# A change to a kernel

A Trainium2 kernel in raw Bass. Each change is traced through the code before it is run; then its result is given, and at the end why.

## The inputs

From the reference program:

~~~python
D_MODEL = 1024
BATCH = 1
SEQ = 1024
DEPTH = 1
DEC_BATCH = 8
DEC_SEQ = 8
PAST_LEN = 8192
PAGE_SIZE = 128
POOL_WINDOWS = (2, 4, 8, 16)
POOL_GROUPS = len(POOL_WINDOWS)
POOL_GROUP_DIM = D_MODEL // 8
POOL_WIDTH = POOL_GROUPS * POOL_GROUP_DIM
POOL_HIST = max(POOL_WINDOWS) - 1
ML_HEADS = 4
ML_WIDTH = D_MODEL
ML_HEAD_DIM = ML_WIDTH // ML_HEADS
ML_CHUNK = 64
M_INIT = -1e30
D_FF = ((8 * D_MODEL + 3 * 256 - 1) // (3 * 256)) * 256
EPS = 1e-6
IN_WIDTHS = (POOL_WIDTH, ML_WIDTH, ML_WIDTH, ML_WIDTH, ML_WIDTH, ML_HEADS, ML_HEADS, D_MODEL, D_MODEL)
N_IN = sum(IN_WIDTHS)
IN_SPLITS = tuple(sum(IN_WIDTHS[:i + 1]) for i in range(len(IN_WIDTHS) - 1))
kernel_name = "hybrid_pool_mlstm_adaln_decode_step"
_drawn_inputs = setup_inputs
def setup_inputs(seed: int = 0) -> dict:
    key = jax.random.key(seed)
    ks = jax.random.split(key, 32)
    nrm = lambda i, shape, s=1.0: jax.random.normal(ks[i], shape, jnp.float32) * s
    D, H, DK = D_MODEL, ML_HEADS, ML_HEAD_DIM
    return {
        "x_prompt": nrm(0, (BATCH, SEQ, D)),
        "x_sample": nrm(1, (DEC_BATCH, DEC_SEQ, D)),
        "c_prompt": nrm(2, (BATCH, D)),
        "c_sample": nrm(3, (DEC_BATCH, D)),
        "state_pool": nrm(4, (DEPTH, DEC_BATCH, POOL_HIST, POOL_WIDTH)),
        "state_mlstm_c": nrm(5, (DEPTH, DEC_BATCH, H, DK, DK), 0.5),
        "state_mlstm_n": nrm(6, (DEPTH, DEC_BATCH, H, DK), 0.5),
        "state_mlstm_m": nrm(7, (DEPTH, DEC_BATCH, H)),
        "g_mix": 1.0 + nrm(8, (DEPTH, D), 0.02),
        "g_ffn": 1.0 + nrm(9, (DEPTH, D), 0.02),
        "g_final": 1.0 + nrm(10, (D,), 0.02),
        "w_ada": nrm(11, (DEPTH, D, 6 * D), 0.5 * D ** -0.5),
        "b_ada": nrm(12, (DEPTH, 6 * D), 0.02),
        "w_in": nrm(13, (DEPTH, D, N_IN), D ** -0.5),
        "b_igate": nrm(14, (DEPTH, H), 0.1),
        "b_fgate": jnp.linspace(3.0, 6.0, H, dtype=jnp.float32)[None, :] + nrm(15, (DEPTH, H), 0.1),
        "w_pool": nrm(16, (DEPTH, POOL_GROUPS, POOL_GROUP_DIM, POOL_GROUP_DIM), POOL_GROUP_DIM ** -0.5),
        "s_pool": 0.5 + nrm(17, (DEPTH, POOL_WIDTH), 0.1),
        "g_head": 1.0 + nrm(18, (DEPTH, ML_WIDTH), 0.02),
        "w_branch_pool": nrm(19, (DEPTH, POOL_WIDTH, D), POOL_WIDTH ** -0.5),
        "w_branch_mlstm": nrm(20, (DEPTH, ML_WIDTH, D), ML_WIDTH ** -0.5),
        "w_out": nrm(21, (DEPTH, D, D), D ** -0.5),
        "w_gate_up": nrm(22, (DEPTH, D, 2 * D_FF), D ** -0.5),
        "w_down": nrm(23, (DEPTH, D_FF, D), D_FF ** -0.5),
    }
def setup_inputs(seed=0):
    import zlib
    import numpy as np
    out = dict(_drawn_inputs(seed))
    spreads = {}
    factors = {'g_ffn': 8.0, 'g_final': 8.604, 's_pool': 3.757, 'g_head': 27.84}
    for name, (base, spread) in spreads.items():
        noise = np.random.default_rng([zlib.crc32(name.encode()), seed]).standard_normal(out[name].shape)
        drawn = base * np.exp(spread * noise) if base else spread * noise
        out[name] = __import__('jax').numpy.asarray(drawn.astype(out[name].dtype))
    for name, factor in factors.items():
        out[name] = (out[name] * factor).astype(out[name].dtype)
    return out
~~~

## The kernel

This version passes the check below. Parts that the changes do not touch are left out, as marked.

~~~python
from contextlib import ExitStack
import concourse.bass as bass
from concourse import mybir
F32 = mybir.dt.float32
F32R = mybir.dt.float32r
ALU = mybir.AluOpType
ACT = mybir.ActivationFunctionType
ds = bass.ds
P = 128
D = 1024
KT = D // P
SEQ = 1024
NB, NT = 8, 8
SMP = NB * NT
T = SEQ + SMP
TT = 9
CH = ((0, 384), (384, 768), (768, T))
GRP = 1 + NB
PW = 512
PG = PW // P
HIST = 15
H = 4
HD = 256
CK = 128
NCK = SEQ // CK
HC = H * NCK
GL = CK + NT
# ... lines 28 to 33 stand in the diff
NA = 6 * KT
V_MIX, V_FFN, V_FIN, V_HEAD, V_POOL, V_ADA = 0, 8, 16, 24, 32, 36
NV = V_ADA + NA
SH1, SC1, GT1, SH2, SC2, GT2 = (KT * j for j in range(6))
Z_U, Z_Q, Z_K, Z_V, Z_O, Z_GP, Z_GM, Z_X, Z_D = 0, 4, 12, 20, 28, 36, 44, 52, 60
GATE_COL = PW + 4 * D
U_L1, U_L2, U_BP, U_BM, U_OUT, U_FFN = 1, 29, 53, 57, 65, 73
T_SS, T_GATE, T_L1, T_L2, T_YP, T_BP, T_BM, T_OUT, T_N2, T_FFN = 8, 9, 10, 38, 62, 66, 74, 82, 90, 91
# ... lines 42 to 74 left out
def trunk(nc, x_prompt, x_sample, c_prompt, c_sample, state_pool, state_c, state_n, state_m,
# ... lines 76 to 84 left out
    top = ExitStack()
    with top:
        top.enter_context(nc.allow_non_contiguous_dma(reason="single columns of gates, stabilisers and normalisers"))
        def sem(name):
            return top.enter_context(nc.semaphore(name))
        def sb(stack, name, shape, dt=F32):
            return stack.enter_context(nc.sbuf_tensor(name, shape, dt))
        ident = sb(top, "ident", [P, P])
        ones = sb(top, "ones", [P, P])
        vec = sb(top, "vec", [P, NV])
# ... lines 95 to 97 left out
        epsc = sb(top, "epsc", [P, 1])
# ... lines 99 to 101 left out
        act_hi = sb(top, "act_hi", [P, KT, T], F32R)
        act_lo = sb(top, "act_lo", [P, KT, T], F32R)
# ... lines 104 to 122 left out
        h32 = stage
# ... lines 124 to 132 left out
        gates = sb(gtab, "gates", [8, T])
        tab = {n: sb(gtab, "tab_" + n, [HC, GL]) for n in
               ("ig", "fg", "abs", "exp", "ln", "lf", "b", "r", "cm", "g", "negg", "mt", "winter", "emt", "wend", "wend16")}
        zeros = sb(gtab, "zeros", [HC, GL])
        ngend = sb(gtab, "ngend", [HC, 2])
        rows2 = sb(gtab, "rows2", [1, 2, HC])
        mnext = sb(gtab, "mnext", [1, HC])
        mprow = sb(gtab, "mprow", [1, HC])
# ... lines 141 to 146 stand in the diff
        neggb = sb(mls, "neggb", [P, 2, H, CK])
        mask = sb(mls, "mask", [P, CK])
        cur = sb(mls, "cur", [P, 2, 5, H])
        vext = sb(mls, "vext", [P, H, E1])
        wexp = sb(mls, "wexp", [P, 2, H, CK])
        pT = sb(mls, "pT", [P, H, CK])
        kw = sb(mls, "kw", [P, H, HD])
        hs = sb(mls, "hs", [P, H, E1])
        hn = sb(mls, "hn", [P, H, E1])
        hf = sb(mls, "hf", [P, H, HD])
        sm = sb(mls, "sm", [P, 8, H])
        mls.close()
        smp = ExitStack()
        kb = sb(smp, "kb", [SMP, NB, HD])
        hsS = sb(smp, "hsS", [SMP, E1])
        oin = sb(smp, "oin", [P, 2, T])
        qkvs = sb(smp, "qkvs", [P, 2, 6, SMP])
        qm = sb(smp, "qm", [P, NB, 2, SMP])
        argS = sb(smp, "argS", [SMP, 2, SMP])
        wexpS = sb(smp, "wexpS", [SMP, 2, SMP])
        pTS = sb(smp, "pTS", [SMP, SMP])
        ks = sb(smp, "ks", [SMP, HD])
        vs = sb(smp, "vs", [SMP, E1])
        hnS = sb(smp, "hnS", [SMP, E1])
        hfS = sb(smp, "hfS", [SMP, HD])
        curD = sb(smp, "curD", [P, 2, NB])
        curC = sb(smp, "curC", [SMP, 2, 4])
        wmask = sb(smp, "wmask", [SMP, 2, NB])
# ... lines 175 to 186 stand in the diff
        dT = sb(grp, "dT", [P, 2, T])
        yp32 = sb(grp, "yp32", [P, T])
        grp.close()
        cs.append(sb(smp, "cs1", [P, NB, 2, E1]))
        smp.close()
        YP0 = KT - PG
        sq = sb(top, "sq", [P, T])
        ssq = sb(top, "ssq", [P, T])
        ffn = ExitStack()
        a_hi = sb(ffn, "a_hi", [P, 2, T], F32R)
        a_lo = sb(ffn, "a_lo", [P, 2, T], F32R)
        a32 = sb(ffn, "a32", [P, 2, T])
        sil = sb(ffn, "sil", [P, T])
# ... lines 200 to 202 left out
        dense = top.enter_context(nc.psum_tensor("dense", [P, 6, 512], F32))
        misc = top.enter_context(nc.psum_tensor("misc", [P, 2, 512], F32))
        def pair(name):
            return [sem(name + "0"), sem(name + "1")]
        consts_ready = sem("consts_ready")
        c_in = sem("c_in")
        small_in, nrow_in, ulast_in, wpool_in = sem("small_in"), sem("nrow_in"), sem("ulast_in"), sem("wpool_in")
# ... lines 210 to 216 stand in the diff
        csig_ready, silu_ready = sem("csig_ready"), sem("silu_ready")
        xsq_ready, ssq_ready, xn_ready = sem("xsq_ready"), sem("ssq_ready"), sem("xn_ready")
        std_ready, diag_ready, x_spilled = sem("std_ready"), sem("diag_ready"), sem("x_spilled")
        h32_ready, hhi_ready, h_ready = sem("h32_ready"), sem("hhi_ready"), sem("h_ready")
        dve_step, act_step, pool_step = sem("dve_step"), sem("act_step"), sem("pool_step")
        gates_ready, gates_out, gates_in = sem("gates_ready"), sem("gates_out"), sem("gates_in")
        lnterm_ready, cummax_ready, mprow_ready = sem("lnterm_ready"), sem("cummax_ready"), sem("mprow_ready")
        g_ready, gexp_ready, tables_ready = sem("g_ready"), sem("gexp_ready"), sem("tables_ready")
        tables_out, tables_in = sem("tables_out"), sem("tables_in")
        ext_in, d_out = sem("ext_in"), sem("d_out")
# ... lines 227 to 233 stand in the diff
        n_ready, nO_ready = sem("n_ready"), sem("nO_ready")
        d_in = pair("d_in")
        yphi_ready = sem("yphi_ready")
        gin_in, oin_in = pair("gin_in"), pair("oin_in")
        yml32_ready, ymlhi_ready, yml_ready = sem("yml32_ready"), sem("ymlhi_ready"), sem("yml_ready")
        m32_ready, mhi_ready, m_ready = sem("m32_ready"), sem("mhi_ready"), sem("m_ready")
        xsum_ready, x1n_ready = sem("xsum_ready"), sem("x1n_ready")
        h2f_ready, h2hi_ready, h2_ready = sem("h2f_ready"), sem("h2hi_ready"), sem("h2_ready")
        sil_ready, a32_ready, ahi_ready = sem("sil_ready"), sem("a32_ready"), sem("ahi_ready")
        x2_ready, x2sq_ready, x2sum_ready = sem("x2_ready"), sem("x2sq_ready"), sem("x2sum_ready")
        rcol_ready, xg_ready = sem("rcol_ready"), sem("xg_ready")
        ytok_act, ytok_dve, y_out = sem("ytok_act"), sem("ytok_dve"), pair("y_out")
# ... lines 246 to 248 left out
        def wait_full(eng, sems, k, i=0, per=0, inc=1):
            slot, n = turn(k, i, per)
            eng.wait_ge(sems[slot], n * inc + inc)
        def wait_free(eng, sems, k, i=0, per=0):
            slot, n = turn(k, i, per)
            if per or n:
                eng.wait_ge(sems[slot], n)
# ... lines 256 to 267 left out
        def row(ap3, k):
            return ap3[:, ds(k, 1), :].rearrange("p o t -> p (o t)")
# ... lines 270 to 276 left out
        def _(sp):
            def w_cols(w, col, n=P):
                return w[:, ds(col, n)].rearrange("(k p) n -> p k n", p=P)
            def load(n, src, i=0, per=0, kt=KT):
                wait_free(sp, raw_free, n, i, per)
                sp.dma_start(raw[:, n % 2, :].rearrange("p (k n) -> p k n", k=kt), src).then_inc(raw_in[n % 2], 16)
# ... lines 283 to 301 left out
            for s in range(2):
                sp.wait_ge(tile_free[s], KT // 2)
            sp.dma_start(z[Z_X:Z_X + KT].rearrange("k p t -> p k t"), xT[:, :, :]).then_inc(x_spilled, 16)
            sp.wait_ge(gates_ready, 2)
            sp.dma_start(gate_rows_p, gates[:, 0:SEQ]).then_inc(gates_out, 16)
            sp.dma_start(gate_rows_s, gates[:, SEQ:T]).then_inc(gates_out, 16)
# ... lines 308 to 327 left out
            for h in range(H):
                sp.dma_start(m_s[0, :, h:h + 1], tab["mt"][h * NB:(h + 1) * NB, GL - 1:GL]).then_inc(outs, 16)
            sp.dma_start(m_p[0], mnext[:, :].rearrange("p (h c) -> p h c", c=NCK)[:, :, NCK - 1]).then_inc(outs, 16)
# ... lines 331 to 356 left out
            sp.wait_ge(outs, 5 * 16)
            sp.wait_ge(d_out, 2 * PG * 16)
# ... lines 359 to 362 left out
            for j in range(2):
                l2_load(j)
            for s in range(2):
                sp.wait_ge(stage_out[s], 14 * 16)
            for c in range(2):
# ... lines 368 to 373 stand in the diff
                    if j % 3 == 1:
                        wait_full(sp, round_full, R_L2 + RPC * (j // 3) + 17, i - 1, 2 * RPC)
                        qk_load(j // 3, i * 2 + j // 3)
                        v_load(j // 3, i * 2 + j // 3)
            def bp_src(n):
                return w_bp[0][:, 256 * (n - U_BP):256 * (n - U_BP) + 256].rearrange("(k p) n -> p k n", p=P)
            for n in (U_BP, U_BP + 1):
# ... lines 381 to 388 stand in the diff
            def head_load(s, h):
                for g, zr in enumerate((Z_Q, Z_K, Z_V)):
                    sp.dma_start(qkvs[:, s, 2 * g:2 * g + 2, :],
                                 z[2 * h + zr:2 * h + zr + 2, :, SEQ:T].rearrange("j p t -> p j t")
                                 ).then_inc(head_in[s], 16)
                for b in range(NB):
                    sp.dma_start(cs[s][:, b, :, 0:HD], state_c[0, b, h].rearrange("(a p) e -> p a e", p=P)
                                 ).then_inc(head_in[s], 16)
            def head_store(s, h, b):
                for a in range(2):
                    wait_full(sp, round_free, R_SMP + RPH * h + 4 + 2 * b + a)
                sp.dma_start(c_s[0, b, h].rearrange("(a p) e -> p a e", p=P), cs[s][:, b, :, 0:HD]
                             ).then_inc(cs_out[s], 16)
            def gp_in(j):
                sp.wait_ge(stage_out[j % 2], (26 + j // 2) * 16)
                sp.dma_start(stage[:, j % 2, :], z[Z_GP + j]).then_inc(gin_in[j % 2], 16)
            def share_out(j):
# ... lines 406 to 419 stand in the diff
            wait_full(sp, round_free, R_UT + 1)
            sp.dma_start(pool_p[0, 0], urows[0:HIST, :]).then_inc(outs, 16)
            for b in range(NB):
                sp.dma_start(pool_s[0, b, HIST - NT:HIST], urows[HIST + b * NT:HIST + (b + 1) * NT, :]).then_inc(outs, 16)
            sp.dma_start(pool_s[0, :, 0:HIST - NT], state_pool[0, :, NT:HIST]).then_inc(outs, 16)
            for j in range(2):
                sp.dma_start(oin[:, j, :], z[Z_O + j]).then_inc(oin_in[j], 16)
            for h in range(H):
                load(U_BP + 2 + h, *((bp_src(U_BP + 2 + h), 0, 0, PG) if h < 2 else (w_cols(w_bm[0], P * (h - 2)),)))
# ... lines 429 to 442 left out
            for j in range(2, KT):
                sp.wait_ge(yml32_ready, j - 1)
                sp.dma_start(oin[:, j % 2, :], z[Z_O + j]).then_inc(oin_in[j % 2], 16)
                if j == 3:
                    wait_full(sp, round_free, R_NOUT)
                    sp.dma_start(n_s[0].rearrange("b h d -> (b h) d"), nout[:, :]).then_inc(outs, 16)
            def rows_in(k, src, i=0, per=0):
                wait_free(sp, tile_free, k, i, per)
                sp.dma_start(stage[:, k % 2, :], src).then_inc(gin_in[k % 2], 16)
            for s in range(2):
                sp.wait_ge(stage_out[s], 30 * 16)
            for j in range(KT):
                rows_in(T_BM + j, z[Z_GM + j])
                if j < 2:
                    sp.wait_ge(yml32_ready, KT - 1 + j)
                else:
                    sp.wait_ge(m32_ready, j - 1)
                sp.dma_start(oin[:, j % 2, :], z[Z_GP + j]).then_inc(oin_in[j % 2], 16)
# ... lines 461 to 492 left out
        def _(pool):
# ... lines 494 to 499 left out
            pool.memset(epsc[:, :], EPS).then_inc(consts_ready, 1)
# ... lines 501 to 503 left out
            for k in range(KT):
# ... lines 505 to 507 left out
                else:
                    pool.wait_ge(ssq_ready, k)
                    pool.tensor_tensor(xssq[:, :], xssq[:, :], xsq[:, k % 2, :], ALU.add).then_inc(ssq_ready, 1)
            wait_full(pool, tile_free, T_SS)
# ... lines 512 to 523 left out
            for g in range(PG):
                pool.dma_start(ext_p[:, g, HIST:HIST + SEQ], z[Z_U + g, :, 0:SEQ]).then_inc(ext_in, 16)
                pool.dma_start(ext_s[:, g, :, HIST:HIST + NT], smp3(z[Z_U + g, :, SEQ:T])).then_inc(ext_in, 16)
            pool.wait_ge(ext_in, 2 * PG * 16)
            wait_full(pool, round_free, R_COLS + 1)
            for g in range(PG):
# ... lines 530 to 549 left out
                pool.dma_start(z[Z_D + g, :, 0:SEQ], ext_p[:, g, HIST:HIST + SEQ]).then_inc(d_out, 16)
                pool.dma_start(smp3(z[Z_D + g, :, SEQ:T]), ext_s[:, g, :, HIST:HIST + NT]).then_inc(d_out, 16)
            pool.wait_ge(d_out, 2 * PG * 16)
            pool.wait_ge(tables_in, 18 * 16)
            pool.wait_ge(outs, 5 * 16)
# ... lines 555 to 557 left out
            pool.memset(vext[:, :, HD:E1], 1.0).then_inc(mls_init, 1)
            pool.memset(cst[:, :, :, :], 0.0).then_inc(mls_init, 1)
            with pool.Fori(0, NCK // 2) as i:
                for c in range(2):
                    ci = i * 2 + c
# ... lines 563 to 565 left out
                    pool.tensor_tensor(neggb[:, c, :, :], neggb[:, c, :, :],
                                       mask[:, :].unsqueeze(1).to_broadcast([P, H, CK]), ALU.add).then_inc(chunk_prep, 1)
                    pool.tensor_copy(cur[:, c, 0:4, :], colp[:, :, :].rearrange("p q (h c) -> p q h c", h=H)
                                     [:, :, :, ds(ci, 1)].rearrange("p q h o -> p q (h o)")).then_inc(chunk_prep, 1)
                    pool.tensor_copy(cur[:, c, 4, :], dec[:, 0, :].rearrange("p (h c) -> p h c", h=H)
                                     [:, :, ds(ci, 1)].rearrange("p h o -> p (h o)")).then_inc(chunk_prep, 1)
            for r in (R_UT - 2, R_UT - 1):
                wait_full(pool, round_free, r)
            pool.memset(vs[:, HD:E1], 1.0).then_inc(vs_init, 1)
# ... lines 575 to 587 left out
            with pool.Fori(0, H // 2) as i:
                for s in range(2):
# ... lines 590 to 592 left out
                    pool.tensor_tensor(argS[:, s, :], row(negg_s, h), maskS[:, :], ALU.add).then_inc(head_prep, 1)
                    pool.tensor_copy(curD[:, s, :], dec[:, 1, ds(h * NB, NB)]).then_inc(head_prep, 1)
                    pool.tensor_copy(curC[:, s, :], scol[:, :, ds(h, 1)].rearrange("p q o -> p (q o)")
                                     ).then_inc(pool_step, 1)
                    pool.wait_ge(pool_step, h + (base + 1))
                    pool.sem_inc(pool_passed, 1)
                    pool.tensor_scalar(wmask[:, s, :], blk[:, :], curC[:, s, 3:4], None, ALU.mult
                                       ).then_inc(head_prep, 1)
# ... lines 601 to 607 stand in the diff
                    for b in range(NB):
                        pool.tensor_scalar(kb[:, b, :], ks[:, :], wmask[:, s, b:b + 1], None, ALU.mult
                                           ).then_inc(head_kb, 1)
            wait_full(pool, tile_free, T_N2)
            for k in range(2, KT):
                pool.wait_ge(h2f_ready, k - 1)
                pool.tensor_tensor((sil[:, :], a32[:, 0, :])[k % 2], hmT[:, k, :], ssq[:, :], ALU.mult
                                   ).then_inc(x1n_ready, 1)
            for k in range(KT):
                pool.wait_ge(x2sq_ready, k + 1)
                s = (sq, sil)[k % 2][:, :]
                if k == 0:
                    pool.tensor_copy(ssq[:, :], s).then_inc(x2sum_ready, 1)
                else:
                    pool.wait_ge(x2sum_ready, k)
                    pool.tensor_tensor(ssq[:, :], ssq[:, :], s, ALU.add).then_inc(x2sum_ready, 1)
        @block.scalar
        def _(act):
# ... lines 626 to 629 left out
            def split_hi(n, i=0, per=0):
                wait_full(act, raw_in, n, i, per, inc=16)
                act.activation(w_hi[:, n % 2, :], raw[:, n % 2, :], ACT.Copy).then_inc(hi_ready, 1)
# ... lines 633 to 641 left out
            def col_std(r):
                wait_full(act, round_full, r)
                act.activation(rcol[:, 0:8], bank(r, 8), ACT.Sqrt, scale=1.0 / D, bias=epsc[:, 0:1]).then_inc(std_ready, 1)
                act.activation(rcol[0:SMP, 8:9], bank(r, 9, SMP)[:, 8:9], ACT.Sqrt, scale=1.0 / D,
                               bias=epsc[0:SMP, 0:1]).then_inc(std_ready, 1)
# ... lines 647 to 657 left out
            def squares(k):
                wait_full(act, tile_full, k)
# ... lines 660 to 662 left out
            def h_high(k):
                act.wait_ge(h32_ready, k + 1)
                act.activation(act_hi[:, k, :], h32[:, k % 2, :], ACT.Copy).then_inc(hhi_ready, 1)
# ... lines 666 to 668 left out
            for a in range(ADA0 // 2):
# ... lines 670 to 686 left out
                if a == A_NORM - 1:
                    wait_full(act, tile_full, T_SS)
                    copy2(T_SS, xssq[:, :]).then_inc(tile_free[T_SS % 2], 1)
# ... lines 690 to 696 left out
            wait_full(act, tile_full, T_GATE)
# ... lines 698 to 704 left out
            act.sem_inc(tile_free[T_GATE % 2], 1)
            split_hi(2)
            def evac(k, part, i=0, per=0, func=ACT.Copy):
                if part == 0:
                    wait_full(act, tile_full, k, i, per)
                    slot, m = turn(k - T_L1, i, per)
                    if per or m:
                        act.wait_ge(stage_out[slot], m * 16)
                    act.activation(wide(stage[:, k % 2, :]), tile_wide(k), func)
                else:
                    act.activation(stage[:, k % 2, 768:T], tile(k, 2), func).then_inc(tile_free[k % 2], 1)
            def store(k, dst, i=0, per=0):
                wait_full(act, tile_free, k, i, per)
# ... lines 718 to 741 left out
            act.activation(tab["exp"][:, :], tab["abs"][:, :], ACT.Exp, scale=-1.0).then_inc(act_step, 1)
# ... lines 743 to 751 left out
            act.activation(tab["emt"][:, :], tab["mt"][:, :], ACT.Exp, scale=-1.0).then_inc(gexp_ready, 1)
# ... lines 753 to 762 left out
            def chunk_act(c, i, slot):
                ci = i * 2 + c
                rb = R_L2 + RPC * c
                if slot == 0:
                    act.wait_ge(chunk_prep, ci * 3 + 3)
# ... lines 768 to 770 left out
                if slot in (0, 1):
                    r = rb + 1 + slot
                    wait_full(act, round_full, r, i, 2 * RPC)
                    for a in range(2):
                        h = 2 * slot + a
                        ins = act.activation(kw[:, h, :], bank(r)[:, HD * a:HD * a + HD], ACT.Copy,
                                             scale=cur[:, c, 3, h:h + 1])
                    ins.then_inc(round_free[r % 2], 1)
                if 4 <= slot < 20 and slot % 4 == 0:
                    h = slot // 4 - 1
                    r = rb + 5 + 4 * h
# ... lines 782 to 787 stand in the diff
                                   ).then_inc(hstd_ready, 1)
                if slot == 23:
                    for a in range(2):
                        r = rb + 21 + a
                        wait_full(act, round_full, r, i, 2 * RPC)
                        act.activation(hmT[:, 4 * a:4 * a + 4, ds(ci * CK, CK)],
                                       bank(r).rearrange("p (j t) -> p j t", t=CK), ACT.Copy
                                       ).then_inc(round_free[r % 2], 1)
            with act.Fori(0, 4) as i:
# ... lines 797 to 803 left out
            for g in range(PG):
                k = T_YP + g
                sc = vec[:, V_POOL + g:V_POOL + g + 1]
                wait_full(act, tile_full, k)
                if g:
                    wait_full(act, tile_free, k - 1)
                copy2(k, yp32[:, :], scale=sc)
                copy2(k, act_hi[:, YP0 + g, :], scale=sc).then_inc(yphi_ready, 1)
            with act.Fori(0, H // 2) as i:
                for s in range(2):
                    h = i * 2 + s
# ... lines 815 to 821 stand in the diff
                    act.wait_ge(msq_ready, h + (NCK + 1))
                    act.activation(smS[:, 4:5], smS[:, 3:4], ACT.Sqrt, scale=1.0 / HD, bias=epsc[0:SMP, 0:1]
                                   ).then_inc(hstd_ready, 1)
                    wait_full(act, round_full, rb + 20, i, 2 * RPH)
                    act.activation(hmT[:, ds(h * 2, 2), SEQ:T], bank(rb + 20, 128).rearrange("p (j t) -> p j t", t=SMP),
                                   ACT.Copy).then_inc(round_free[(rb + 20) % 2], 1)
                    split_hi(U_BP + 2 + s, i, 2)
            with act.Fori(0, KT // 2) as i:
                for j in range(2):
# ... lines 831 to 843 stand in the diff
                    split_hi(U_OUT + 2 + j, i, 2)
            col_std(R_N2)
            act.wait_ge(x1n_ready, 2)
            copy2(T_N2, ssq[:, :]).then_inc(tile_free[T_N2 % 2], 1)
            for k in range(KT):
                act.wait_ge(h2f_ready, k + 1)
                act.activation(act_hi[:, k, :], h32[:, k % 2, :], ACT.Copy).then_inc(h2hi_ready, 1)
            def silu(k, f, i, per=12):
                wait_full(act, tile_full, k, i, per)
                act.wait_ge(a32_ready, i * 2 + (f + 1))
                copy2(k, sil[:, :], ACT.Silu).then_inc(sil_ready, 1)
            def ffn_act(i, last=False):
                n, k = U_FFN + 1, T_FFN + 1
                for f in range(2):
# ... lines 858 to 860 left out
                    wait_full(act, tile_full, k + 2 * f, i, 12)
# ... lines 862 to 866 left out
                wait_full(act, tile_full, k + 3, i, 12)
# ... lines 868 to 870 left out
                for j in (4, 5):
                    wait_full(act, tile_full, last_tile(n + j), i, 12)
# ... lines 873 to 878 left out
            for k in range(KT):
# ... lines 880 to 882 left out
                act.activation((sq, sil)[k % 2][:, :], hmT[:, k, :], ACT.Square).then_inc(x2sq_ready, 1)
# ... lines 884 to 888 left out
            for tt in range(TT):
                k, rows = T_Y + tt, P if tt < 8 else SMP
                wait_full(act, tile_full, k)
# ... lines 892 to 896 left out
        def _(dve):
# ... lines 898 to 909 left out
            def split_lo(n, i=0, per=0):
                dve.wait_ge(hi_ready, i * per + (n + 1))
                dve.tensor_tensor(w_lo[:, n % 2, :], raw[:, n % 2, :], w_hi[:, n % 2, :].bitcast(F32), ALU.subtract
                                  ).then_inc(raw_free[n % 2], 1)
# ... lines 914 to 921 left out
            def low_rows(k, src, hi_sem, out_sem):
                dve.wait_ge(hi_sem, k + 1)
                dve.tensor_tensor(act_lo[:, k, :], src, act_hi[:, k, :].bitcast(F32), ALU.subtract).then_inc(out_sem, 1)
# ... lines 925 to 937 left out
            def take_x(k):
                wait_full(dve, tile_full, k)
                dve.wait_ge(xsq_ready, k + 1)
                dve.tensor_copy(wide(xT[:, k, :]), tile_wide(k))
                dve.tensor_copy(xT[:, k, 768:T], tile(k, 2)).then_inc(tile_free[k % 2], 1)
# ... lines 943 to 948 left out
            dve.tensor_copy(vec[:, :], bank(R_VEC, NV)).then_inc(round_free[R_VEC % 2], 1)
# ... lines 950 to 1019 left out
            def chunk_dve(c, i, slot):
                ci = i * 2 + c
# ... lines 1022 to 1035 left out
                if 4 <= slot < 20:
                    h, q = slot // 4 - 1, slot % 4
                    r = rb + 5 + 4 * h + q
                    if q == 1:
                        wait_full(dve, round_free, r - 1, i, per)
                        wait_full(dve, round_full, r, i, per)
                        dve.tensor_tensor(hn[:, h, :], bank(r, E1), hs[:, h, :], ALU.add).then_inc(round_free[r % 2], 1)
# ... lines 1043 to 1051 left out
                if slot == 20:
# ... lines 1053 to 1058 left out
                    dve.wait_ge(hstd_ready, ci + 1)
# ... lines 1060 to 1075 left out
            dve.tensor_copy(nT[:, :, :].rearrange("p a r -> p (a r)"), bank(R_UT, 2 * HC)).then_inc(round_free[R_UT % 2], 1)
            wait_full(dve, round_full, R_UT + 1)
            dve.tensor_copy(urows[:, :], bank(R_UT + 1, PW, HIST + SMP)).then_inc(round_free[(R_UT + 1) % 2], 1)
            wait_full(dve, round_free, R_UT)
            for g in range(PG):
                k = T_YP + g
                dve.wait_ge(yphi_ready, g + 1)
                dve.tensor_tensor(act_lo[:, YP0 + g, :], yp32[:, :], act_hi[:, YP0 + g, :].bitcast(F32), ALU.subtract
                                  ).then_inc(tile_free[k % 2], 1)
            def gated(k, dst, i, per):
                sg = stage[:, k % 2, :]
                wait_full(dve, tile_full, k, i, per)
                dve.tensor_tensor(wide(dst), tile_wide(k), wide(sg), ALU.mult)
                dve.tensor_tensor(dst[:, 768:T], tile(k, 2), sg[:, 768:T], ALU.mult).then_inc(tile_free[k % 2], 1)
            with dve.Fori(0, H // 2) as i:
                enter(i, 14)
                for s in range(2):
# ... lines 1093 to 1096 left out
                    def share(o):
                        wait_full(dve, gin_in, 2 * s + o, i, 4, 16)
# ... lines 1099 to 1103 left out
                    dve.tensor_copy(cs[s][:, :, :, HD], by_head(nT)).then_inc(n_ready, 1)
# ... lines 1105 to 1110 left out
                    dve.tensor_copy(ks[:, :], bank(rb + 1, HD, SMP)).then_inc(head_keys, 1)
                    dve.tensor_copy(vs[:, 0:HD], bank(rb + 1, 512, SMP)[:, HD:512]).then_inc(round_free[(rb + 1) % 2], 1)
# ... lines 1113 to 1125 left out
                    for b in range(NB):
                        for a in range(2):
                            r = 4 + 2 * b + a
                            full(r)
                            dve.scalar_tensor_tensor(out=cs[s][:, b, a, :], in0=cs[s][:, b, a, :],
                                                     scalar=curD[:, s, b:b + 1], in1=bank(rb + r, E1),
                                                     op0=ALU.mult, op1=ALU.add).then_inc(round_free[(rb + r) % 2], 1)
                        if b == 4:
                            share(0)
                        if b == 1:
# ... lines 1136 to 1138 left out
                            dve.tensor_scalar(hfS[:, :], hnS[:, 0:HD], smS[:, 6:7], None, ALU.mult).then_inc(hf_ready, 1)
                    for r in (18, 19):
                        wait_full(dve, round_free, rb + r, i, per)
                    dve.tensor_copy(by_head(nO), cs[s][:, :, :, HD]).then_inc(nO_ready, 1)
                    share(1)
                    split_lo(U_BP + 2 + s, i, 2)
# ... lines 1145 to 1175 stand in the diff
            with dve.Fori(0, 4) as i:
                enter(i, 6)
                for j in range(2):
                    k = T_OUT + j
                    kt = i * 2 + j
# ... lines 1181 to 1186 stand in the diff
                                             op0=ALU.mult, op1=ALU.add)
                    dve.scalar_tensor_tensor(out=x1[:, 768:SEQ], in0=tile(k, 2, 0, 256), scalar=gt[:, 0:1],
                                             in1=xin[:, 768:SEQ], op0=ALU.mult, op1=ALU.add)
                    dve.tensor_tensor(x1[:, SEQ:T], gsm[:, 0, :], xin[:, SEQ:T], ALU.add).then_inc(tile_free[k % 2], 1)
# ... lines 1191 to 1197 stand in the diff
                                          in1=vec[:, V_FFN:V_FFN + KT].unsqueeze(2).to_broadcast([P, KT, GRP]),
                                          op0=ALU.add, op1=ALU.mult))
            recip_cols(2)
            diagonals(sq)
            for k in range(KT):
                s = (sil, a32[:, 0, :])[k % 2]
                s = s[:, :]
                if k < 2:
                    if k == 0:
                        wait_full(dve, tile_full, T_N2)
# ... lines 1208 to 1215 stand in the diff
            def silu_taken(k, m):
                dve.wait_ge(sil_ready, m)
                dve.sem_inc(tile_free[k % 2], 1)
            def ffn_dve(i, last=False):
                n, k = U_FFN + 1, T_FFN + 1
                for f in range(2):
                    if f:
                        silu_taken(k + 1, i * 2 + 2)
                        split_lo(n + 3, i, 6)
                    t = k + 2 * f
                    wait_full(dve, tile_full, t, i, 12)
                    dve.tensor_tensor(wide(a32[:, f, :]), tile_wide(t), wide(sil[:, :]), ALU.mult)
                    dve.tensor_tensor(a32[:, f, 768:T], tile(t, 2), sil[:, 768:T], ALU.mult).then_inc(a32_ready, 1)
                    dve.wait_ge(ahi_ready, i * 2 + (f + 1))
                    dve.tensor_tensor(a_lo[:, f, :], a32[:, f, :], a_hi[:, f, :].bitcast(F32), ALU.subtract
                                      ).then_inc(tile_free[t % 2], 1)
# ... lines 1232 to 1237 left out
                for o in range(KT):
# ... lines 1239 to 1241 left out
                    wait_full(dve, tile_full, t, i, 12)
# ... lines 1243 to 1247 left out
                    dve.tensor_tensor(smp3(g), smp3(tile(t, 2, 256, 320)), per_batch(gt[:, 1:GRP]), ALU.mult
                                      ).then_inc(tile_free[t % 2], 1)
                    wait_full(dve, tile_free, t, i, 12)
                    dve.tensor_tensor(x1[:, SEQ:T], g, x1[:, SEQ:T], ALU.add).then_inc(x2_ready, 1)
# ... lines 1252 to 1259 left out
            for tt in range(TT):
                k, rows = T_Y + tt, P if tt < 8 else SMP
                wait_full(dve, tile_full, k)
# ... lines 1263 to 1267 left out
        def _(pe):
            def one_pass(k, n, off, xr, p, first, last, x_hi, x_lo):
# ... lines 1270 to 1273 left out
                if last and p == 2:
                    ins.then_inc(tile_full[k % 2], 1)
            def products(k, n, off, kk, last, x_hi, x_lo):
                for p in range(3):
                    one_pass(k, n, off, kk, p, kk == 0, last, x_hi, x_lo)
            def halves(n, i=0, per=0):
                wait_full(pe, raw_free, n, i, per)
            def free_tile(k, i=0, per=0):
                wait_free(pe, tile_free, k, i, per)
# ... lines 1283 to 1286 left out
            def unit(n, k, i=0, per=0, between=None, tper=None):
                halves(n, i, per)
                free_tile(k, i, per if tper is None else tper)
                for kk in range(KT):
                    products(k, n, P * kk, kk, kk == KT - 1, act_hi, act_lo)
# ... lines 1292 to 1304 stand in the diff
                free_tile(k)
                for j in range(TT):
                    rows = P if j < 8 else SMP
                    c = j // 3
                    ins = pe.transpose(tile(k, c, P * (j - 3 * c), P * (j - 3 * c) + rows),
                                       xtok[0:rows, j, P * k:P * k + P], ident[0:rows, 0:rows])
                ins.then_inc(tile_full[k % 2], 1)
            def sum_partitions(k, src):
                free_tile(k)
                for c, (t0, t1) in enumerate(CH):
                    ins = pe.matmul(tile(k, c), ones[:, :], src[:, t0:t1], start=True, stop=True)
                ins.then_inc(tile_full[k % 2], 1)
# ... lines 1317 to 1334 left out
            for a in range(ADA0 // 2):
                r0, r1 = ada_rounds(a)
                wait_full(pe, ada_in, a, inc=16)
# ... lines 1338 to 1443 left out
            with pe.Fori(0, NCK // 2) as i:
                for j in range(6):
                    def between(kk, j=j):
                        chunk_pe(j // 3, i, (j % 3) * 8 + kk)
# ... lines 1448 to 1469 left out
            with pe.Fori(0, H // 2) as i:
                for s in range(2):
# ... lines 1472 to 1476 left out
                    def branch(lo, hi):
# ... lines 1478 to 1480 left out
                        for m in range(lo, hi):
                            o, kk, p = m // (3 * PG), m // 3 % PG, m % 3
# ... lines 1483 to 1597 left out
~~~

## The check

Each version is built for the chip and then run in the instruction-level simulator with its race detector on. The run must end, and the outputs must be finite and agree with the reference within bounds. A version can fail by a data race, a semaphore race, a deadlock, NaN or inf, wrong values, a read of memory that it has not written, or a refusal by the build. The simulator fills memory that was never written with NaN and refuses most reads of bytes that still belong to an earlier tile. The race detector takes semaphore waits and drains, with what follows from them, as order. Queue order serves between TensorE's matmuls and transposes, except in the row-tile case below; on another engine it does not order a compute instruction's write after an earlier compute instruction's read, whatever the distance. It also counts as data races, when nothing orders them, two engines on one PSUM bank and 32-partition quadrant, reads included; two matmuls from different row tiles of one tiling mode into one bank and quadrant; and two Pool instructions in which different Q7 cores both read or both write the same 16 partitions, the cores being counted from each operand's start partition. A wait on an engine's compute instruction covers its earlier compute instructions. Most reads of SBUF or PSUM bytes last written under another tensor's name are refused, padding included.

## Change 1, to the kernel above

~~~diff
--- before.py
+++ after.py
@@ -28,6 +28,7 @@
 E1 = HD + 1
 FF = 2816
 FT = FF // P
+LEAD = 2
 FI = FT // 2
 EPS = 1e-6
 NEG = -1e30
@@ -141,6 +142,9 @@
         invcnt = sb(gtab, "invcnt", [P, PG, 16])
         gtab.close()
         hmT = sb(top, "hmT", [P, KT, T])
+        nrow = sb(top, "nrow", [HC, HD])
+        ulast = sb(top, "ulast", [P, PG, HIST + SMP])
+        warm = sb(top, "warm", [P, 1])
         mls = ExitStack()
         cst = sb(mls, "cst", [P, H, 2, E1])
         qkv = sb(mls, "qkv", [P, 2, 24, CK])
@@ -175,12 +179,10 @@
         smS = sb(smp, "smS", [SMP, 8])
         maskS = sb(smp, "maskS", [SMP, SMP])
         blk = sb(smp, "blk", [SMP, NB])
-        nrow = sb(smp, "nrow", [HC, HD])
         nT = sb(smp, "nT", [P, 2, HC])
         nO = sb(smp, "nO", [P, 2, HC])
         nout = nrow
         urows = sb(smp, "urows", [HIST + SMP, PW])
-        ulast = sb(smp, "ulast", [P, PG, HIST + SMP])
         cs = [sb(smp, "cs0", [P, NB, 2, E1])]
         grp = ExitStack()
         wpool = sb(grp, "wpool", [P, PG, P])
@@ -210,7 +212,7 @@
         x_in = [sem(f"x_in{j}") for j in range(3)]
         raw_in, raw_free = pair("raw_in"), pair("raw_free")
         ada_in, ada_free = pair("ada_in"), pair("ada_free")
-        hi_ready = sem("hi_ready")
+        hi_ready, table_loaded = sem("hi_ready"), sem("table_loaded")
         tile_full, tile_free = pair("tile_full"), pair("tile_free")
         round_full, round_free = pair("round_full"), pair("round_free")
         stage_out = pair("stage_out")
@@ -227,7 +229,7 @@
         qk_in, v_in, mls_init, chunk_prep = pair("qk_in"), pair("v_in"), sem("mls_init"), sem("chunk_prep")
         weights_exp, inter_ready = sem("weights_exp"), sem("inter_ready")
         msq_ready, hstd_ready, hf_ready = sem("msq_ready"), sem("hstd_ready"), sem("hf_ready")
-        outs = sem("outs")
+        outs, state_out = sem("outs"), sem("state_out")
         head_in, cs_out = pair("head_in"), pair("cs_out")
         vs_init, head_prep, head_keys, head_kb = sem("vs_init"), sem("head_prep"), sem("head_keys"), sem("head_kb")
         pe_passed, pool_passed = sem("pe_passed"), sem("pool_passed")
@@ -368,6 +370,8 @@
                 v_load(c, c)
             for j in range(2, 6):
                 l2_load(j)
+            sp.dma_start(nrow[:, :], state_n[0].rearrange("b h d -> (b h) d")).then_inc(nrow_in, 16)
+            sp.dma_start(ulast[:, :, :], z[Z_U:Z_Q, :, SEQ - HIST:T].rearrange("g p t -> p g t")).then_inc(ulast_in, 16)
             with sp.Fori(1, 4) as i:
                 for j in range(6):
                     l2_load(j, i, 6)
@@ -381,8 +385,6 @@
                 load(n, bp_src(n), kt=PG)
             for r in (R_UT - 2, R_UT - 1):
                 wait_full(sp, round_free, r)
-            sp.dma_start(nrow[:, :], state_n[0].rearrange("b h d -> (b h) d")).then_inc(nrow_in, 16)
-            sp.dma_start(ulast[:, :, :], z[Z_U:Z_Q, :, SEQ - HIST:T].rearrange("g p t -> p g t")).then_inc(ulast_in, 16)
             sp.dma_start(wpool[:, :, :], w_pool[0].rearrange("g c d -> c g d")).then_inc(wpool_in, 16)
             for g in range(2):
                 sp.dma_start(dT[:, g, :], z[Z_D + g]).then_inc(d_in[g], 16)
@@ -406,14 +408,14 @@
                 wait_full(sp, tile_free, T_BP + j)
                 sp.dma_start(z[Z_GP + j], stage[:, j % 2, :]).then_inc(stage_out[j % 2], 16)
             head_load(0, 0)
-            for j in range(2):
-                gp_in(j)
-            for h in range(H):
-                sp.dma_start(c_p[0, 0, h].rearrange("(a p) e -> p a e", p=P), cst[:, h, :, 0:HD]).then_inc(outs, 16)
-                sp.dma_start(n_p[0, 0, h].rearrange("(a p o) -> p a o", p=P, o=1), cst[:, h, :, HD:E1]).then_inc(outs, 16)
             for g in range(2, PG):
                 wait_full(sp, tile_full, T_YP + g - 2)
                 sp.dma_start(dT[:, g % 2, :], z[Z_D + g]).then_inc(d_in[g % 2], 16)
+            for h in range(H):
+                sp.dma_start(c_p[0, 0, h].rearrange("(a p) e -> p a e", p=P), cst[:, h, :, 0:HD]).then_inc(state_out, 16)
+                sp.dma_start(n_p[0, 0, h].rearrange("(a p o) -> p a o", p=P, o=1), cst[:, h, :, HD:E1]).then_inc(state_out, 16)
+            for j in range(2):
+                gp_in(j)
             for g in range(2, PG):
                 wait_full(sp, tile_free, T_YP + g)
             head_load(1, 1)
@@ -601,7 +603,7 @@
                     for b in range(NB):
                         pool.tensor_copy(qm[:, b, :, NT * b:NT * b + NT], qkvs[:, s, 0:2, NT * b:NT * b + NT]
                                          ).then_inc(head_prep, 1)
-                    pool.wait_ge(outs, 13 * 16)
+                    pool.wait_ge(state_out, 2 * H * 16)
                     pool.wait_ge(head_keys, h + 1)
                     pool.wait_ge(head_prep, h * 11 + 11)
                     pool.sem_inc(pool_passed, 1)
@@ -782,6 +784,9 @@
                     wait_full(act, round_full, r, i, 2 * RPC)
                     act.activation(hs[:, h, :], bank(r, E1), ACT.Copy, scale=cur[:, c, 1, h:h + 1]
                                    ).then_inc(round_free[r % 2], 1)
+                if slot in (18, 22):
+                    act.activation(warm[:, :], epsc[:, :], ACT.Sqrt if slot == 18 else ACT.Exp).then_inc(table_loaded, 1)
+                    act.wait_ge(table_loaded, ci * 2 + (1 if slot == 18 else 2))
                 if slot == 20:
                     act.wait_ge(msq_ready, ci + 1)
                     act.activation(sm[:, 4, :], sm[:, 3, :], ACT.Sqrt, scale=1.0 / HD, bias=epsc[:, 0:1]
@@ -815,7 +820,7 @@
                     rb = R_SMP + RPH * s
                     act.wait_ge(head_prep, h * 11 + 11)
                     act.activation(wexpS[:, s, :], argS[:, s, :], ACT.Exp, bias=curC[:, s, 0:1]).then_inc(weights_exp, 1)
-                    act.wait_ge(outs, 13 * 16)
+                    act.wait_ge(state_out, 2 * H * 16)
                     wait_full(act, round_full, rb + 2, i, 2 * RPH)
                     act.activation(hsS[:, :], bank(rb + 2, E1, SMP), ACT.Copy, scale=curC[:, s, 1:2]
                                    ).then_inc(round_free[(rb + 2) % 2], 1)
@@ -831,13 +836,18 @@
                     kt = i * 2 + j
                     act.wait_ge(yml32_ready, kt + 1)
                     act.activation(row(act_hi, kt), row(hmT, kt), ACT.Copy).then_inc(ymlhi_ready, 1)
-            with act.Fori(0, 4) as i:
+            with act.Fori(0, 3) as i:
                 for j in range(2):
                     wait_full(act, tile_full, T_BM + j, i, 2)
                     split_hi(U_BM + 2 + j, i, 2)
+            wait_full(act, tile_full, T_BM + 6)
+            split_hi(U_OUT)
+            wait_full(act, tile_full, T_BM + 7)
             for k in range(KT):
                 act.wait_ge(m32_ready, k + 1)
                 act.activation(act_hi[:, k, :], hmT[:, k, :], ACT.Copy).then_inc(mhi_ready, 1)
+                if k == 1:
+                    split_hi(U_OUT + 1)
             with act.Fori(0, 4) as i:
                 for j in range(2):
                     wait_full(act, tile_full, T_OUT + j, i, 2)
@@ -1145,31 +1155,44 @@
                 leave(H // 2, 14)
             wait_full(dve, round_full, R_NOUT)
             dve.tensor_copy(nout[:, :], bank(R_NOUT, HD, HC)).then_inc(round_free[R_NOUT % 2], 1)
-            with dve.Fori(0, KT // 2) as i:
+            for kt in range(KT):
+                y = hmT[:, kt, :]
+                wait_full(dve, oin_in, kt, inc=16)
+                dve.scalar_tensor_tensor(out=y, in0=y, scalar=vec[:, V_HEAD + kt:V_HEAD + kt + 1], in1=oin[:, kt % 2, :],
+                                         op0=ALU.mult, op1=ALU.mult).then_inc(yml32_ready, 1)
+                if kt:
+                    dve.wait_ge(yml32_ready, kt)
+                    low_rows(kt - 1, hmT[:, kt - 1, :], ymlhi_ready, yml_ready)
+            dve.wait_ge(yml32_ready, KT)
+            low_rows(KT - 1, hmT[:, KT - 1, :], ymlhi_ready, yml_ready)
+            def merged(i, j, between=None):
+                k = T_BM + j
+                kt = i * 2 + j
+                m = row(hmT, kt)
+                wait_full(dve, gin_in, KT + j, i, 2, 16)
+                if between is None:
+                    wait_full(dve, raw_free, U_BM + 1 + j, i, 2)
+                gated(k, sq[:, :], i, 2)
+                wait_full(dve, tile_free, k, i, 2)
+                if between is not None:
+                    between()
+                wait_full(dve, oin_in, KT + j, i, 2, 16)
+                dve.tensor_tensor(m, oin[:, j, :], sq[:, :], ALU.add).then_inc(m32_ready, 1)
+                if between is None:
+                    split_lo(U_BM + 2 + j, i, 2)
+            def first_blocks():
+                low_rows(0, hmT[:, 0, :], mhi_ready, m_ready)
+                low_rows(1, hmT[:, 1, :], mhi_ready, m_ready)
+                split_lo(U_OUT + 1)
+            with dve.Fori(0, 3) as i:
                 for j in range(2):
-                    kt = i * 2 + j
-                    y = row(hmT, kt)
-                    wait_full(dve, oin_in, j, i, 2, 16)
-                    dve.scalar_tensor_tensor(out=y, in0=y, scalar=vec[:, ds(kt + V_HEAD, 1)], in1=oin[:, j, :],
-                                             op0=ALU.mult, op1=ALU.mult).then_inc(yml32_ready, 1)
-                    dve.wait_ge(ymlhi_ready, kt + 1)
-                    dve.tensor_tensor(row(act_lo, kt), y, row(act_hi, kt).bitcast(F32), ALU.subtract
-                                      ).then_inc(yml_ready, 1)
-            with dve.Fori(0, 4) as i:
-                for j in range(2):
-                    k = T_BM + j
-                    kt = i * 2 + j
-                    m = row(hmT, kt)
-                    wait_full(dve, gin_in, KT + j, i, 2, 16)
-                    wait_full(dve, raw_free, U_BM + 1 + j, i, 2)
-                    gated(k, sq[:, :], i, 2)
-                    wait_full(dve, tile_free, k, i, 2)
-                    wait_full(dve, oin_in, KT + j, i, 2, 16)
-                    dve.tensor_tensor(m, oin[:, j, :], sq[:, :], ALU.add).then_inc(m32_ready, 1)
-                    split_lo(U_BM + 2 + j, i, 2)
-            for k in range(KT):
+                    merged(i, j)
+            merged(3, 0)
+            dve.wait_ge(raw_free[U_OUT % 2], U_OUT // 2 + 1)
+            merged(3, 1, first_blocks)
+            for k in range(2, KT):
                 low_rows(k, hmT[:, k, :], mhi_ready, m_ready)
-            dve.wait_ge(outs, 24 * 16)
+            dve.wait_ge(outs, 16 * 16)
             for s in range(2):
                 dve.wait_ge(cs_out[s], 2 * NB * 16)
             link(dve.memset(ssq[:, :], 0.0))
@@ -1181,6 +1204,7 @@
                     x1, xin = row(hmT, kt), stage[:, k % 2, :]
                     gt = mod[:, ds(kt + GT1, 1), :].rearrange("p o g -> p (o g)")
                     wait_full(dve, tile_full, k, i, 2)
+                    split_lo(U_OUT + 2 + j, i, 2)
                     wait_full(dve, gin_in, 16 + j, i, 2, 16)
                     link(dve.tensor_tensor(smp3(gsm[:, 0, :]), smp3(tile(k, 2, 256, 320)), per_batch(gt[:, 1:GRP]), ALU.mult))
                     dve.scalar_tensor_tensor(out=wide(x1), in0=tile_wide(k), scalar=gt[:, 0:1], in1=wide(xin),
@@ -1191,7 +1215,6 @@
                     wait_full(dve, tile_free, k, i, 2)
                     link(dve.tensor_tensor(sq[:, :], x1, x1, ALU.mult))
                     link(dve.tensor_tensor(ssq[:, :], ssq[:, :], sq[:, :], ALU.add))
-                    split_lo(U_OUT + 2 + j, i, 2)
                 leave(4, 6)
             dve.sem_inc(xsum_ready, 1)
             link(dve.scalar_tensor_tensor(out=amp2[:, :, :], in0=mod[:, SC2:SC2 + KT, :], scalar=1.0,
@@ -1208,8 +1231,10 @@
                     dve.tensor_tensor(wide(s), wide(hmT[:, k, :]), tile_wide(T_N2), ALU.mult)
                     dve.tensor_tensor(s[:, 768:T], hmT[:, k, 768:T], tile(T_N2, 2), ALU.mult).then_inc(x1n_ready, 1)
                 dve.wait_ge(x1n_ready, k + 1)
+                if k == 1:
+                    low_rows(0, h32[:, 0, :], h2hi_ready, h2_ready)
                 norm_rows(k, s, amp2, SH2, h2f_ready, h2_ready)
-                if k:
+                if k > 1:
                     low_rows(k - 1, h32[:, (k - 1) % 2, :], h2hi_ready, h2_ready)
             low_rows(KT - 1, h32[:, (KT - 1) % 2, :], h2hi_ready, h2_ready)
             dve.wait_ge(h2_ready, KT)
@@ -1292,13 +1317,16 @@
                     if between is not None:
                         between(kk)
             def two_units(n, k, ready):
-                for j in range(2):
-                    halves(n + j)
-                    free_tile(k + j)
-                for kk in range(KT):
-                    pe.wait_ge(ready, kk + 1)
-                    for j in range(2):
-                        products(k + j, n + j, P * kk, kk, kk == KT - 1, act_hi, act_lo)
+                for kk in range(KT + LEAD):
+                    for j, b in enumerate((kk, kk - LEAD)):
+                        if not 0 <= b < KT:
+                            continue
+                        if b == 0:
+                            halves(n + j)
+                            free_tile(k + j)
+                        if j == 0:
+                            pe.wait_ge(ready, kk + 1)
+                        products(k + j, n + j, P * b, b, b == KT - 1, act_hi, act_lo)
             def turn_x(k):
                 if k % 4 == 0:
                     pe.wait_ge(x_in[k // 4], 16)
~~~

### Trace

1. The hunks in order.
 - `LEAD = 2`.
 - `nrow`, `ulast` move from `smp` to `top`, after `hmT`; new `warm` [P,1].
 - New semaphores `table_loaded`, `state_out`.
 - SP loads `nrow` and `ulast` before its `Fori(1, 4)`.
 - SP: `dT` loads for g=2,3, then `c_p`/`n_p` on `state_out`, then `gp_in`.
 - Pool and ACT wait on `state_out` for `2 * H * 16`.
 - ACT: table warm-ups at slots 18 and 22.
 - ACT: T_BM loop cut to 3 trips, unit `U_OUT` and `U_OUT + 1` peeled.
 - DVE: the y loop unrolled with `low_rows` one block late; `merged` with `first_blocks`; `outs` wait 16*16.
 - DVE: `split_lo` earlier in the T_OUT loop; `low_rows(0)` earlier in the h2 loop.
 - PE: `two_units` staggered by LEAD.

2. Space. `nrow` takes 1024 bytes and `ulast` 4*79*4 = 1264. `mls` adds up to 64368 bytes from its base. Old `smp` with `cs1` added up to 68700; new adds up to 66412, on a base about 2288 plus `warm` higher. The old smp peak therefore grows only by `warm`, and mls stays below it at about 66.7 KB. The printed `ffn` tensors with `sq`, `ssq` are far smaller. Closed.

3. Do the shifted `smp` tensors land on live `mls` bytes? `kb` (0 to 8192) and `hsS` (to 9220) still face `cst` (to 8224). `nT`, `nO`, `urows` fall on `qkv` and the front of `neggb`, as before. `cs0` is now 33600 to 50048 (`neggb` to `kw`), `wpool` 50048 to 52096 (`kw`, `hs`), `dT` 52096 to 60800 (`hs`, `hn`, `hf`). SP writes these after `for r in (R_UT - 2, R_UT - 1)` frees, which ACT gives in slot 23 of the last chunk, after PE's last rounds; PE's earlier `kw` reads and the DVE work behind them precede. Closed.

4. Early `nrow`/`ulast` writes. The `top` area after `hmT` may lie on old `gtab` bytes. Could a table reader still be active? SP has passed `sp.wait_ge(outs, 5 * 16)` (the `mt` and `mnext` DMAs) and `sp.wait_ge(d_out, 2 * PG * 16)`. The d DMAs follow Pool's `wait_full(pool, round_free, R_COLS + 1)`, so the column transposes, the earlier evacuations and Pool's use of `invcnt` lie behind. Lines 359 to 362 are left out. DRAM side: `z[Z_U:Z_Q]` is covered by `sp.wait_ge(stage_out[s], 14 * 16)`, the 28 L1 stores. `nrow` and `ulast` are next written only by their own DMA and by `nout`, an alias of `nrow`. No reader found left open.

5. `outs` counts: 4 `m_s` + 1 `m_p` = 5; `pool_p` 1, `pool_s` 8 and 1, `n_s` 1 make 16. `dve.wait_ge(outs, 16 * 16)` is the full total. `state_out`: 4 heads * 2 = 8 DMAs, `2 * H * 16` = 128, also the full total, so no partial count can meet it. Pool waits it before `kb`, ACT before `hsS`, the two that cover `cst`.

6. Can the new SP order lock? The `dT` loads wait on `tile_full` of T_YP and T_YP+1, which need `d_in` 0 and 1, `wpool` and freed L2 tiles, all issued earlier. Nothing there needs `state_out` or `gin_in`. DVE's `share` needs `gp_in` only inside its later loop. The order of `gin_in` increments per slot is unchanged.

7. Warm-ups: chunk ci raises `table_loaded` to 2ci+1 at slot 18 and 2ci+2 at slot 22: 1 and 2 at ci=0, 9 and 10 at ci=4, 15 and 16 at ci=7. Each write is waited before the next, so ACT's writes to `warm` are ordered; `epsc` was set by Pool's memset. Sqrt and Exp of 1e-6 are finite, and `warm` is not read in the printed code.

8. The y loop. At kt=0 `yml32_ready` rises to 1. At kt=1 the second y is written, then `dve.wait_ge(yml32_ready, 1)` and `low_rows(0)`, which waits `ymlhi_ready` 1. The middle trip kt=4 handles block 3; after the loop a wait for 8 and block 7. `oin_in` for kt=7 is slot 1, 64, as before. SP refills `oin` on `yml32_ready`, which comes before the low part, so no cycle. `yml_ready` reaches 8.

9. T_BM units. ACT's three trips split units 59 to 64. Unit 65 (`U_OUT`, slot 1) follows `tile_full` of T_BM+6, which consumed unit 63. Unit 66 (slot 0) follows T_BM+7 and unit 64. `hi_ready` stays in unit order. `act_hi` is overwritten only after T_BM+7.

10. DVE `merged`. In trips 0 to 2, `raw_free` of the preceding `split_lo` orders the earlier read of `sq` before the new write. `merged(3, 0)` awaits unit 64 (slot 0, 33) and splits unit 65 with `hi_ready` 66. Does `merged(3, 1)`, which skips that wait, rewrite `sq` under the m-add of `merged(3, 0)`? `dve.wait_ge(raw_free[U_OUT % 2], U_OUT // 2 + 1)` is slot 1, 33: units 1,3,...,65 are 33 increments, so it is exactly the latest one, and it covers the add. Closed.

11. `first_blocks` cycle? `low_rows(0)` and `(1)` need `mhi_ready` 2, hence `m32_ready` 2, long met, and ACT past T_BM+7, which DVE awaited too in `gated`. `split_lo(66)` needs `hi_ready` 67, which ACT gives right after k=1. ACT's k=7 needs `m32_ready` 8, given after `first_blocks`. No cycle there. SP's load of unit 66 is left out; its raw slot is free after `merged(2, 1)`. `act_lo` is written after PE's last T_BM reads. `range(2, KT)` completes `m_ready` to 8.

12. T_OUT: `split_lo(U_OUT + 2 + j)` now sits after `tile_full`, so PE is done with that `w_lo` slot (67 over 65). ACT splits on the same tile and awaits nothing from this trip. SP's loads here are left out. The step count of `enter(i, 6)` stays at three links per j.

13. `two_units`: kk=0 and 1 run unit n alone; at kk=2 block 2 of n and block 0 of n+1, after its own `halves` and `free_tile`; at kk=7 block 7 of n sets `tile_full` and block 5 of n+1 follows; at kk=8 and 9 blocks 6 and 7 of n+1. No ready wait is missed, because block b of n+1 is waited two trips earlier. The two tiles use different thirds of `dense`. Refilling `w_hi` after tile k touches only slot n. For U_OUT, `m_ready` 3 follows `split_lo(66)`; no lock.

14. h2: at k=1 both x1n writes are done, so ACT passes `x1n_ready` 2, does `copy2(T_N2, ...)` and makes `act_hi[0]`; `low_rows(0)` then runs before `norm_rows(1)`. Blocks 1 to 6 follow at k=2 to 7, block 7 at the end. `h32` slot 0 is rewritten at k=2 with `low_rows(0)` already issued.

15. No fault follows from the printed lines. The riskiest access is the early `nrow`/`ulast` write over old `gtab` bytes, which lies behind `sp.wait_ge(d_out, 2 * PG * 16)`; next is the `sq` rewrite, closed by the explicit `raw_free` wait. The remaining doubt is in SP's left-out load order for steps 11 and 12. The forecast is that it passes.

Verdict before the run: it passes the check (chance of passing: 80 in 100).

### Result

The version passed the check.

## Why change 1 passed

A near version failed with a semaphore race:

~~~text
SemaphoreRace: SP (I-418) increments semaphore 167:outs from 208 to 224 and is not ordered after Pool (I-1140)'s wait for it >= 208, which can be met by SP (I-392) (incremented it to 96), SP (I-393) (incremented it to 112), SP (I-394) (incremented it to 128), SP (I-395) (incremented it to 144), SP (I-396) (incremented it to 160), SP (I-397) (incremented it to 176), SP (I-398) (incremented it to 192), SP (I-399) (incremented it to 208) and also by SP (I-393) (incremented it to 112), SP (I-394) (incremented it to 128), SP (I-395) (incremented it to 144), SP (I-396) (incremented it to 160), SP (I-397) (incremented it to 176), SP (I-398) (incremented it to 192), SP (I-399) (incremented it to 208 [cut]
~~~

From that version to this one:

~~~diff
--- before.py
+++ after.py
@@ -230,5 +230,5 @@
         weights_exp, inter_ready = sem("weights_exp"), sem("inter_ready")
         msq_ready, hstd_ready, hf_ready = sem("msq_ready"), sem("hstd_ready"), sem("hf_ready")
-        outs = sem("outs")
+        outs, state_out = sem("outs"), sem("state_out")
         head_in, cs_out = pair("head_in"), pair("cs_out")
         vs_init, head_prep, head_keys, head_kb = sem("vs_init"), sem("head_prep"), sem("head_keys"), sem("head_kb")
@@ -413,6 +413,6 @@
                 sp.dma_start(dT[:, g % 2, :], z[Z_D + g]).then_inc(d_in[g % 2], 16)
             for h in range(H):
-                sp.dma_start(c_p[0, 0, h].rearrange("(a p) e -> p a e", p=P), cst[:, h, :, 0:HD]).then_inc(outs, 16)
-                sp.dma_start(n_p[0, 0, h].rearrange("(a p o) -> p a o", p=P, o=1), cst[:, h, :, HD:E1]).then_inc(outs, 16)
+                sp.dma_start(c_p[0, 0, h].rearrange("(a p) e -> p a e", p=P), cst[:, h, :, 0:HD]).then_inc(state_out, 16)
+                sp.dma_start(n_p[0, 0, h].rearrange("(a p o) -> p a o", p=P, o=1), cst[:, h, :, HD:E1]).then_inc(state_out, 16)
             for j in range(2):
                 gp_in(j)
@@ -604,5 +604,5 @@
                         pool.tensor_copy(qm[:, b, :, NT * b:NT * b + NT], qkvs[:, s, 0:2, NT * b:NT * b + NT]
                                          ).then_inc(head_prep, 1)
-                    pool.wait_ge(outs, 13 * 16)
+                    pool.wait_ge(state_out, 2 * H * 16)
                     pool.wait_ge(head_keys, h + 1)
                     pool.wait_ge(head_prep, h * 11 + 11)
@@ -821,5 +821,5 @@
                     act.wait_ge(head_prep, h * 11 + 11)
                     act.activation(wexpS[:, s, :], argS[:, s, :], ACT.Exp, bias=curC[:, s, 0:1]).then_inc(weights_exp, 1)
-                    act.wait_ge(outs, 13 * 16)
+                    act.wait_ge(state_out, 2 * H * 16)
                     wait_full(act, round_full, rb + 2, i, 2 * RPH)
                     act.activation(hsS[:, :], bank(rb + 2, E1, SMP), ACT.Copy, scale=curC[:, s, 1:2]
@@ -1193,5 +1193,5 @@
             for k in range(2, KT):
                 low_rows(k, hmT[:, k, :], mhi_ready, m_ready)
-            dve.wait_ge(outs, 24 * 16)
+            dve.wait_ge(outs, 16 * 16)
             for s in range(2):
                 dve.wait_ge(cs_out[s], 2 * NB * 16)
~~~

The place that could most easily break was the SP reorder. It issues the `dT` loads for g = 2, 3 before the eight `c_p`/`n_p` stores. With all stores on `outs`, the near version's Pool waited for 208, which is 5 + 8 = 13 increments of 16. The message shows SP I-418 raising `outs` from 208 to 224, unordered with that wait. The wait could then be met without one of I-392 to I-399, likely with I-418 (evidently the `pool_p` store) in its place, while `cst` was still being read and `kb` lies over it.

Before the change, the stores came first and the `dT` loads followed. SP then awaited `wait_full(sp, tile_free, T_YP + g)`, which depends on those loads, so the checker likely took the stores and their increments of `outs` as finished.

The new version gives the eight stores their own `state_out`, and Pool and ACT wait for `2 * H * 16` = 128, the full total. No other increment exists to replace a missing one. `outs` keeps 5 + 11 = 16 increments, which DVE awaits. The deciding rule comes from the message: an increment beyond a wait's value is a race when it is ordered neither after that wait nor after the increments that the wait counted, and the wait can also be met with it in place of one of them.

The trace in hindsight. The forecast was right, and step 5 decided it: eight increments, wait 128, "no partial count can meet it". Its recount of `outs` (16) holds. Step 15 named `nrow`/`ulast` and `sq` as riskiest, so it did not see that after the reorder the old wait for 13 * 16 on `outs` would race, which the new semaphore avoids.

Step 13 is false in "different thirds of `dense`": the buffer has six banks and a tile three chunks, so each tile takes half.

Step 4 rested partly on left-out lines and closed with "No reader found left open"; steps 11 and 12 left SP's load order open. The pass settles those doubts for the simulator only.

To carry over. When DMA stores are moved behind loads whose completion a later wait proves, check whether a partial-count wait on a shared semaphore can be met by a later increment; a separate semaphore awaited at its full total removes that.
